# A change to a kernel

A Trainium2 kernel in Tile for eight cores. Each change is traced through the code before it is run; then its result is given, and at the end why.

## The inputs

From the reference program:

~~~python
D_MODEL = 1024
BATCH = 1
SEQ = 256
DEPTH = 1
HEAD_DIM = 64
FOX_HEADS = 6
DIL_CONFIGS = ((128, 1), (512, 4), (2048, 16))
DIL_HEADS_PER_GROUP = 2
DIL_GROUPS = len(DIL_CONFIGS)
DIL_HEADS = DIL_HEADS_PER_GROUP * DIL_GROUPS
MEM_HEADS = 4
MEM_LEN = 256
FOX_W = FOX_HEADS * HEAD_DIM
DIL_W = DIL_HEADS * HEAD_DIM
MEM_W = MEM_HEADS * HEAD_DIM
N_BRANCHES = 3
QBLK = 128
DBLK = 128
T5_BUCKETS = 32
T5_MAX_EXACT = T5_BUCKETS // 2
T5_MAX_DISTANCE = 2048
N_EXPERTS = 32
TOP_K = 4
D_FF_EXPERT = D_MODEL
SWIGLU_LIMIT = 7.0
SWIGLU_ALPHA = 1.702
EBLK = 128
LN_EPS = 1e-5
DEEPNORM_ALPHA = (2 * DEPTH) ** 0.25
DEEPNORM_BETA = (8 * DEPTH) ** -0.25
OFF_FOX_QKV = 0
OFF_FOX_F = OFF_FOX_QKV + 3 * FOX_W
OFF_DIL_QKV = OFF_FOX_F + FOX_HEADS
OFF_MEM_Q = OFF_DIL_QKV + 3 * DIL_W
OFF_GATES = OFF_MEM_Q + MEM_W
D_IN = OFF_GATES + N_BRANCHES * D_MODEL
kernel_name = 'hybrid_fox_dilated_mem_moe_block'
~~~

The reference program's inputs, by name, type and shape, before any split over the cores:

~~~text
x: bfloat16 [1, 256, 1024]
mem: bfloat16 [1, 256, 1024]
w_in: bfloat16 [1, 1024, 5638]
b_fgate: bfloat16 [1, 6]
t5_bias: bfloat16 [32, 6]
w_mem_kv: bfloat16 [1, 1024, 512]
w_br_fox: bfloat16 [1, 384, 1024]
w_br_dil: bfloat16 [1, 384, 1024]
w_br_mem: bfloat16 [1, 256, 1024]
w_out: bfloat16 [1, 1024, 1024]
ln1_g: bfloat16 [1, 1024]
ln1_b: bfloat16 [1, 1024]
w_router: bfloat16 [1, 1024, 32]
b_router: bfloat16 [1, 32]
w_exp_in: bfloat16 [1, 32, 1024, 2048]
b_exp_in: bfloat16 [1, 32, 2048]
w_exp_out: bfloat16 [1, 32, 1024, 1024]
b_exp_out: bfloat16 [1, 32, 1024]
ln2_g: bfloat16 [1, 1024]
ln2_b: bfloat16 [1, 1024]
~~~

## The kernel

This version passes the check below. Lines that stand in the diff are not repeated here, as marked.

~~~python
import math
import numpy as np
import ml_dtypes
from concourse import bass, mybir
BF = mybir.dt.bfloat16
F32 = mybir.dt.float32
ALU = mybir.AluOpType
ACT = mybir.ActivationFunctionType
AX = mybir.AxisListType
GROUPS = [list(range(8))]
NEG = -1.0e30
ALPHA = 2.0 ** 0.25
C = 64
AXES = ("core_a", "core_b", "hbm")
def input_shard_spec():
    return {
        "w_br_fox": (None, None, AXES),
        "w_br_dil": (None, None, AXES),
        "w_br_mem": (None, None, AXES),
        "w_out": (None, AXES, None),
        "w_exp_in": (None, AXES, None, None),
        "b_exp_in": (None, AXES, None),
        "w_exp_out": (None, AXES, None, None),
        "b_exp_out": (None, AXES, None),
    }
def _bucket(dist):
    d = np.asarray(dist, dtype=np.int32)
    nf = np.maximum(d, 16).astype(np.float32)
    large = 16 + (np.log(nf / np.float32(16)) / np.float32(math.log(2048 / 16)) * np.float32(16)).astype(np.int32)
    large = np.minimum(large, 31)
    return np.where(d < 16, d, large)
def _bias_tables():
    t = np.zeros((8, 33, 512), np.float32)
    i = np.arange(512)
    d = 255 - i
    for c in range(8):
        if c < 3:
            ok = d >= 0
        elif c < 6:
            dil = (1, 4, 16)[c - 3]
            ok = (d >= 0) & (d % dil == 0) & (d // dil <= 128)
            b = _bucket(np.clip(d, 0, None))
            for k in range(512):
                if ok[k]:
                    t[c, b[k], k] = 1.0
        else:
            ok = np.ones(512, bool)
        t[c, 32] = np.where(ok, 0.0, NEG)
    return t.astype(ml_dtypes.bfloat16)
def _consts():
    p = np.arange(128)
    ident = np.eye(128, dtype=np.float32)
    cols = [ident]
    cols.append(-(p[:, None] <= p[None, :]).astype(np.float32))
    cols.append((p[:, None] < p[None, :]).astype(np.float32))
    cols.append(ident[::-1])
    selz = np.zeros((128, 240), np.float32)
    selz[p, 112 + p % 16] = 1.0
    cols.append(selz)
    ct = (p // 64) * 16 + p % 16
    cols.append((ct[:, None] == ct[None, :]).astype(np.float32) / 1024.0)
    qs = np.zeros((128, 128), np.float32)
    for q in range(4):
        qs[q] = ((p // 16) % 4 == q)
    cols.append(qs)
    cols.append(np.tile(np.arange(1, C + 1, dtype=np.float32)[None], (128, 1)))
    return np.concatenate(cols, axis=1).astype(ml_dtypes.bfloat16)
def _percore():
    f = np.zeros((8, 128, 256), np.float32)
    for c in range(8):
        for t in range(16):
            f[c, 16 * c + t, 112 + t] = 1.0
        f[c, :, 240] = 1.0 if c < 3 else 0.0
        f[c, :, 241] = 1.0 if 3 <= c < 6 else 0.0
    return f.astype(ml_dtypes.bfloat16)
def kernel(tc, ins, outs):
    nc = tc.nc
    ET = mybir.EngineType
    with tc.manual_schedule(engines={ET.SP, ET.PE}):
        _body(tc, ins, outs)
def _body(tc, ins, outs):
    nc = tc.nc
    v, s, g, pe, sp = nc.vector, nc.scalar, nc.gpsimd, nc.tensor, nc.sync
    out = outs[0]
    x = ins["x"][0]
    mem = ins["mem"][0]
    w_in = ins["w_in"][0]
    w_mem = ins["w_mem_kv"][0]
    cst_d = nc.inline_tensor(_consts(), name="cst_tab")
    pc_d = nc.inline_tensor(_percore(), name="pc_tab")
    oht_d = nc.inline_tensor(_bias_tables(), name="oht_tab")
    NCST = cst_d.shape[1]
    per = tc.alloc_tile_pool(name="per", bufs=1)
    ex0 = tc.alloc_tile_pool(name="ex0", bufs=1)
# ... lines 95 to 102 stand in the diff
            tc.add_manual_dep(i.ins, big[-depth].ins.name,
                              mybir.DependencyInfo(mybir.DependencyClass.Sync, mybir.DependencyReason.DATA),
                              reason="bound the DMA backlog")
        big.append(i)
    def W(val, lo, hi):
        return nc.s_assert_within(val, lo, hi, skip_runtime_bounds_check_because="bounded by core index")
    x_sb = att.tile([128, 2, 1024], BF, name="x_sb")
    srct = att.tile([128, 2, 1024], BF, name="srct")
    cst = per.tile([128, NCST], BF, name="cst")
    xr = x.rearrange("(c p) d -> p c d", p=128)
    mr = mem.rearrange("(c p) d -> p c d", p=128)
    s.dma_start(out=cst[:], in_=cst_d[:, :])
    bound(sp.dma_start(out=x_sb[:], in_=xr), 5)
    ident = cst[:, 0:128]
    ntri = cst[:, 128:256]
    ustr = cst[:, 256:384]
    flip = cst[:, 384:512]
    selz = cst[:, 512:752]
    Lb = cst[:, 752:880]
    qsel = cst[0:4, 880:1008]
    iota1 = cst[:, 1008:1008 + C]
    pid = sp.partition_id()
    is3 = (pid >= 3)
    is6 = (pid >= 6)
    oht = att.tile([33, 512], BF, name="oht")
    tab = att.tile([33, 2], BF, name="tab")
    pc = att.tile([128, 256], BF, name="pc")
    wf = att.tile([128, 8, 2], BF, name="wf")
    bfg = att.tile([1, 2], BF, name="bfg")
    wq = att.tile([128, 8, 128], BF, name="wq")
    wk = att.tile([128, 8, 128], BF, name="wk")
    wv = att.tile([128, 8, 128], BF, name="wv")
# ... lines 135 to 141 stand in the diff
    lt6 = sp.snap(1 - is6)
    ge6 = sp.snap(is6 * 1)
    toff = W(sp.snap((pid - 3) * 2 * is3 * (1 - is6)), 0, 4)
    foff = W(sp.snap(1152 + pid * 2 * (1 - is3)), 1152, 1156)
# ... lines 146 to 179 stand in the diff
    w1v = ins["w_exp_in"][0]
    w2v = ins["w_exp_out"][0]
    def load_expert(pool, e):
        w1 = pool.tile([128, 8, 2048], BF, name=f"w1_{e}", tag=f"w1_{e % 3}")
        w2 = pool.tile([128, 8, 1024], BF, name=f"w2_{e}", tag=f"w2_{e % 3}")
        kk = 4 if e == 3 else 2
        dep = 3 if e == 3 else 4
        for nn in (0, 2, 1, 3):
            for k0 in range(0, 8, kk):
# ... lines 189 to 197 stand in the diff
    Wt[1] = load_expert(ex0, 1)
    LG = att.tile([128, 8, 8], F32, name="LG")
    OTA = att.tile([128, 8, 256], BF, name="OTA")
# ... lines 201 to 207 stand in the diff
        return cc.remote_dma_broadcast_einops(dst, srct_, remote_sem=S[i], **kw)
# ... lines 209 to 240 stand in the diff
        s.mul(hi[:], p_[:], scale)
        v.scalar_tensor_tensor(lo[:], in0=p_[:], scalar=scale, in1=hi[:], op0=ALU.mult, op1=ALU.subtract)
        return hi, lo
    p_ = ps([128, 256])
# ... lines 245 to 277 stand in the diff
                p_ = psc[h * 2 + hf]
# ... lines 279 to 294 stand in the diff
    for h in range(2):
        for hf in range(2):
            pe.matmul(psc[h * 2 + hf][:], lhsT=flip, rhs=B[:, h, 128 - 128 * hf:384 - 128 * hf], start=False, stop=False, skip_group_check=True)
    for hf in range(2):
        qs = slice(hf * 128, (hf + 1) * 128)
        for j, (qq, kk) in enumerate(((ql, kh_), (qh, kl), (qh, kh_))):
# ... lines 301 to 310 stand in the diff
    for i in range(4):
        if i % 2 == 0:
            v.tensor_scalar(Pb[:, i, :], P32[:, i, :], rden[:, i:i + 1], None, op0=ALU.mult)
        else:
            s.mul(Pb[:, i, :], P32[:, i, :], rden[:, i:i + 1])
    PT = att.tile([128, 2, 2, 256], BF, name="PT")
    oT = att.tile([128, 256], BF, name="oT")
    po = ps([128, 256])
    for h in range(2):
        p_ = ps([128, 2, 256], BF)
        for kc in range(2):
            for hf in range(2):
                pe.transpose(p_[:, kc, hf * 128:(hf + 1) * 128], Pb[:, h * 2 + hf, kc * 128:(kc + 1) * 128], ident)
        if h == 0:
            v.tensor_copy(PT[:, h], p_[:])
        else:
            s.copy(PT[:, h], p_[:])
    for h in range(2):
        for kc in range(2):
            pe.matmul(po[h * 64:(h + 1) * 64, :], lhsT=vv[:, kc, h * 64:(h + 1) * 64], rhs=PT[:, h, kc, :], start=kc == 0, stop=kc == 1)
    v.tensor_copy(oT[:], po[:])
    inc1 = send(1, OTA[:], oT[:], repeat="R p f -> S p R f")
    cc.wait_inc(S[0], inc0, acquire=[LG[:]])
    cc.wait_inc(S[1], inc1, acquire=[OTA[:]])
    gt = att.tile([128, 3, 256], F32, name="gt")
    for b in range(3):
        p_ = ps([128, 256])
# ... lines 338 to 361 stand in the diff
    v.tensor_tensor(M[:], in0=M[:], in1=LGv[:, 5, :, 0], op=ALU.min)
    dd = att.tile([128, 3, 4], F32, name="dd")
    v.tensor_sub(dd[:], M[:].unsqueeze(1).to_broadcast([128, 3, 4]), LGv[:, 3:6, :, 0])
    s.activation(dd[:], dd[:], ACT.Exp)
    v.tensor_mul(dd[:], dd[:], LGv[:, 3:6, :, 1])
    v.tensor_add(M[:], dd[:, 0, :], dd[:, 1, :])
    v.tensor_add(M[:], M[:], dd[:, 2, :])
    v.reciprocal(M[:], M[:])
    v.tensor_mul(dd[:], dd[:], M[:].unsqueeze(1).to_broadcast([128, 3, 4]))
    wb = att.tile([128, 3, 2, 2, 64], BF, name="wb")
    ddv = dd[:].rearrange("p g (h c) -> p g c h", h=2)
    for hf in range(2):
        v.tensor_copy(wb[:, :, hf], ddv[:, :, hf, :].unsqueeze(3).to_broadcast([128, 3, 2, 64]))
    WB = [ps([128, 2, 256], tag="c") for _ in range(2)]
    for gi in range(3):
        for hf in range(2):
            pe.matmul(WB[gi // 2][:, gi % 2, hf * 128:(hf + 1) * 128], lhsT=wb[:, gi, hf].rearrange("p h f -> p (h f)"), rhs=ident,
                      start=True, stop=True)
    OTs = att.tile([128, 3, 256], BF, name="OTs")
    for gi in range(3):
        v.tensor_tensor(OTs[:, gi, :], in0=OTA[:, 3 + gi, :], in1=WB[gi // 2][:, gi % 2, :], op=ALU.mult)
    tb = att.tile([128, 3, 256], F32, name="tb")
    for b, (r0, r1) in ((0, (0, 3)), (2, (6, 8)), (1, (3, 6))):
        p_ = ps([128, 256])
        for r_ in range(r0, r1):
            pe.matmul(p_[:], lhsT=wbr[:, r_, :], rhs=OTs[:, r_ - 3, :] if b == 1 else OTA[:, r_, :], start=r_ == r0, stop=r_ == r1 - 1)
        v.scalar_tensor_tensor(tb[:, b, :], in0=gt[:, b, :], scalar=1.0, in1=p_[:], op0=ALU.add, op1=ALU.mult)
    mg = att.tile([128, 256], BF, name="mg")
    v.tensor_add(tb[:, 0, :], tb[:, 0, :], tb[:, 2, :])
    v.tensor_add(mg[:], tb[:, 0, :], tb[:, 1, :])
    yp = att.tile([128, 2, 1024], BF, name="yp", tag="P32")
    for ch in range(2):
        for n in range(2):
            p_ = ps([128, 512])
            pe.matmul(p_[:], lhsT=mg[:, ch * 128:(ch + 1) * 128], rhs=wo[:, n * 512:(n + 1) * 512], start=True, stop=True)
            if n == 0:
                v.tensor_scalar(yp[:, ch, n * 512:(n + 1) * 512], p_[:], 0.5 / ALPHA, None, op0=ALU.mult)
# ... lines 399 to 464 stand in the diff
    v.scalar_tensor_tensor(gx[:, 32:64], in0=ee[:], scalar=sm[:], in1=gx[:, 0:32], op0=ALU.mult, op1=ALU.subtract)
    cc.wait_inc(S[3], inc, acquire=[H[:]])
    xchg(4, GA[:], gx[:], repeat="R (c t) f -> S (R t) c f", sizes={"c": 2})
    att.release()
    ex2 = tc.alloc_tile_pool(name="ex2", bufs=1, reuse_waits="tile")
    mo = tc.alloc_tile_pool(name="mo", bufs=1, reuse_waits="tile")
    Wt[2] = load_expert(ex2, 2)
    pid_v = v.partition_id()
    onesb = mo.tile([128, 128], BF, name="onesb")
    v.memset(onesb[:], 1.0)
    G4 = mo.tile([128, 2, 4], F32, name="G4")
    v.tensor_tensor(G4[:], in0=GA[:, :, bass.ds(pid_v * 4, 4)], in1=GA[:, :, bass.ds(pid_v * 4 + 32, 4)], op=ALU.add)
    mk = mo.tile([128, 2, 4], BF, name="mk")
    v.tensor_scalar(mk[:], G4[:], 0.0, None, op0=ALU.is_gt)
    pp = ps([128, 2, 4])
    pe.matmul(pp[:, 0, :], lhsT=ustr, rhs=mk[:, 0, :], start=True, stop=True)
    pe.matmul(pp[:, 1, :], lhsT=onesb[:], rhs=mk[:, 0, :], start=True, stop=False)
    pe.matmul(pp[:, 1, :], lhsT=ustr, rhs=mk[:, 1, :], start=False, stop=True)
    pm = mo.tile([128, 2, 4], F32, name="pm")
    v.scalar_tensor_tensor(pm[:], in0=pp[:], scalar=1.0, in1=mk[:], op0=ALU.add, op1=ALU.mult)
    D = mo.tile([128, 2, 4, C], BF, name="D")
    GD = mo.tile([128, 2, 4, 2, C], BF, name="GD")
    for ch in range(2):
        v.tensor_tensor(D[:, ch], in0=iota1.unsqueeze(1).to_broadcast([128, 4, C]),
                        in1=pm[:, ch, :].unsqueeze(2).to_broadcast([128, 4, C]), op=ALU.is_equal)
    xg = mo.tile([128, 4, 8, C], BF, name="xg")
    for ch in range(2):
        for dup in range(2):
            g.tensor_tensor(GD[:, ch, :, dup, :], in0=D[:, ch], in1=G4[:, ch, :].unsqueeze(2).to_broadcast([128, 4, C]), op=ALU.mult)
    g4b = mo.tile([128, 2, 4], BF, name="g4b")
    v.tensor_copy(g4b[:], G4[:])
    actb = mo.tile([128, 4, 8, C], BF, name="actb")
    Y = mo.tile([128, 4, 1024], BF, name="Y")
    GT = mo.tile([128, 4, 256], BF, name="GT")
    G4T = mo.tile([128, 256], BF, name="G4T")
    v.memset(G4T[:], 0.0)
    acc = [[None, None], [None, None]]
    yp2 = mo.tile([128, 2, 1024], BF, name="yp2")
    def combine(n, e):
        for ch in range(2):
            pe.matmul(acc[n][ch][:], lhsT=GT[:, e, ch * 128:(ch + 1) * 128], rhs=Y[:, e, n * 512:(n + 1) * 512],
                      start=False, stop=e == 3, skip_group_check=True)
    for e in range(4):
        if e == 3:
            Wt[3] = load_expert(ex0, 3)
        w1, w2 = Wt[e]
        for kq in range(2):
            p_ = ps([128, 4, C])
            for k4 in range(4):
                k = kq * 4 + k4
                for ch in range(2):
                    pe.matmul(p_[:, k4, :], lhsT=H[:, ch, k * 128:(k + 1) * 128], rhs=D[:, ch, e, :], start=ch == 0, stop=ch == 1)
            if kq == 0:
                v.tensor_copy(xg[:, e, 0:4, :], p_[:])
            else:
                s.copy(xg[:, e, 4:8, :], p_[:])
        for half in range(2):
            pg = ps([128, 4, C])
            pl_ = ps([128, 4, C])
            for dst, m0 in ((pg, half * 4), (pl_, half * 4 + 8)):
                for mi in range(4):
                    mm = m0 + mi
                    pe.matmul(dst[:, mi, :], lhsT=b1[:, mm * 128:(mm + 1) * 128], rhs=ident[:, e:e + 1].to_broadcast([128, C]),
                              start=True, stop=False)
                    for k in range(8):
                        pe.matmul(dst[:, mi, :], lhsT=w1[:, k, mm * 128:(mm + 1) * 128], rhs=xg[:, e, k, :],
                                  start=False, stop=k == 7)
            gg = mo.tile([128, 4 * C], F32, name="gg", tag="gg", bufs=2)
            ll = mo.tile([128, 4 * C], F32, name="ll", tag="ll", bufs=2)
            th = mo.tile([128, 4 * C], F32, name="th", tag="th", bufs=2)
            v.tensor_scalar(gg[:], pg[:].rearrange("p a c -> p (a c)"), 7.0, 0.5, op0=ALU.min, op1=ALU.mult)
            s.activation(th[:], gg[:], ACT.Tanh, scale=1.702)
            v.tensor_scalar(ll[:], pl_[:].rearrange("p a c -> p (a c)"), 7.0, -7.0, op0=ALU.min, op1=ALU.max)
            v.scalar_tensor_tensor(th[:], in0=th[:], scalar=1.0, in1=gg[:], op0=ALU.add, op1=ALU.mult)
            v.scalar_tensor_tensor(actb[:, e, half * 4:half * 4 + 4, :].rearrange("p a c -> p (a c)"), in0=ll[:], scalar=1.0, in1=th[:],
                                   op0=ALU.add, op1=ALU.mult)
        if e == 0:
            p_ = ps([128, 4, 256], BF)
            for e_ in range(4):
                for ch in range(2):
                    pe.transpose(p_[:, e_, ch * 128:(ch + 1) * 128], GD[:, ch, e_].rearrange("p d c -> p (d c)"), ident)
            v.tensor_copy(GT[:, 0:2], p_[:, 0:2])
            s.copy(GT[:, 2:4], p_[:, 2:4])
            p_ = ps([4, 256], BF)
            for ch in range(2):
                pe.transpose(p_[:, ch * 128:(ch + 1) * 128], g4b[:, ch, :], ident)
            v.tensor_copy(G4T[0:4, :], p_[:])
        if e == 0:
            for n in range(2):
                for ch in range(2):
                    acc[n][ch] = ps([128, 512], tag="c")
# ... lines 556 to 569 stand in the diff
                s.copy(Y[:, e, n * 512:(n + 1) * 512], py[:])
            if e == 3:
                combine(n, e)
                v.tensor_scalar(yp2[:, 0, n * 512:(n + 1) * 512], acc[n][0][:], 1.0 / ALPHA, None, op0=ALU.mult)
                s.mul(yp2[:, 1, n * 512:(n + 1) * 512], acc[n][1][:], 1.0 / ALPHA)
                xchg(5 + n, YR[:, :, n * 512:(n + 1) * 512], yp2[:, :, n * 512:(n + 1) * 512],
                     rearrange="R (S t) c f -> S (R t) c f", sizes={"t": 16})
# ... lines 577 to 599 stand in the diff
    psA.release()
    ex0.release()
    per.release()
~~~

## The check

Each version is built for the chip and then run in the instruction-level simulator with its race detector on. The run must end, and the outputs must be finite and agree with the reference within bounds. A version can fail by a data race, a semaphore race, a deadlock, NaN or inf, wrong values, a read of memory that it has not written, or a refusal by the build. The simulator fills memory that was never written with NaN and refuses most reads of bytes that still belong to an earlier tile. Tile gives a tile its slot at its first write; tiles of one tag take their slots in the order in which the code first writes them, while other ready work may be reordered; a deadlock over slots is found when the kernel is built. The race detector takes semaphore waits and drains, with what follows from them, as order. Queue order serves between TensorE's matmuls and transposes, except in the row-tile case below; on another engine it does not order a compute instruction's write after an earlier compute instruction's read, whatever the distance. It also counts as data races, when nothing orders them, two engines on one PSUM bank and 32-partition quadrant, reads included; two matmuls from different row tiles of one tiling mode into one bank and quadrant; and two Pool instructions in which different Q7 cores both read or both write the same 16 partitions, the cores being counted from each operand's start partition. A wait on an engine's compute instruction covers its earlier compute instructions. Most reads of SBUF or PSUM bytes last written under another tensor's name are refused, padding included.

## Change 1, to the kernel above

~~~diff
--- before.py
+++ after.py
@@ -95,8 +95,8 @@
     att = tc.alloc_tile_pool(name="att", bufs=1)
     psA = tc.alloc_tile_pool(name="psA", bufs=1, space=bass.MemoryType.PSUM)
     drm = tc.alloc_tile_pool(name="drm", bufs=1, space=bass.MemoryType.DRAM)
-    def ps(shape, dt=F32, tag="b"):
-        return psA.tile(shape, dt, tag=tag, bufs=4, name=tag)
+    def ps(shape, dt=F32, tag="b", bufs=None):
+        return psA.tile(shape, dt, tag=tag, bufs={"b": 3, "c": 4, "w": 1}[tag], name=tag)
     big = []
     def bound(i, depth):
         if len(big) >= depth:
@@ -135,7 +135,24 @@
     wg = att.tile([128, 8, 3, 128], BF, name="wg")
     wbr = att.tile([128, 8, 128], BF, name="wbr")
     wo = att.tile([128, 1024], BF, name="wo")
+    B = att.tile([128, 2, 384], BF, name="B")
+    vec = att.tile([2, 512], BF, name="vec")
+    vd = drm.tile([2, 512], BF, name="vd")
+    vdap = vd[:]
+    br = per.tile([128, 32], BF, name="br")
+    b1 = per.tile([128, 2048], BF, name="b1")
+    b2 = per.tile([128, 1024], BF, name="b2")
     v.memset(tab[:], 1.0)
+    v.memset(oht[:], 0.0)
+    v.memset(wf[:], 0.0)
+    g.memset(srct[:], 0.0)
+    g.memset(B[:], 0.0)
+    v.memset(br[:], 0.0)
+    v.memset(b1[:], 0.0)
+    v.memset(b2[:], 0.0)
+    ldum = per.tile([128, 1], F32, name="ldum")
+    v.memset(ldum[:], 1.0)
+    s.activation(ldum[:], ldum[:], ACT.Ln)
     qoff = W(sp.snap(pid * 128 + is3 * (1158 - 384) + is6 * (2310 - 1158 - 384)), 0, 2438)
     koff = W(sp.snap(qoff * (1 - is6)), 0, 1414)
     moff = W(sp.snap((pid - 6) * is6 * 128), 0, 128)
@@ -146,34 +163,66 @@
     boff = W(sp.snap(pid * 2 * (1 - is3)), 0, 4)
     def kp(ap):
         return ap.rearrange("(k p) n -> p k n", p=128)
-    sp.dma_start(out=oht[:], in_=oht_d[bass.ds(pid, 1), :, :].rearrange("o p n -> (o p) n"))
+    def after(i, j):
+        tc.add_manual_dep(i.ins, j.ins.name, mybir.DependencyInfo(mybir.DependencyClass.Sync, mybir.DependencyReason.DATA),
+                          reason="waits for the load of the other branch")
+    def on6(dst, sr):
+        return sp.dma_start(out=dst, in_=sr, cond=(ge6 != 0))
+    def on0(dst, sr, a_):
+        b_ = sp.dma_start(out=dst, in_=sr, cond=(lt6 != 0))
+        tc.declare_no_dep(b_.ins, a_.ins, reason="one of the two runs")
+        bound(b_, 4)
+    sp.dma_start(out=oht[:], in_=oht_d[bass.ds(pid, 1), :, :].rearrange("o p n -> (o p) n"), cond=(lt6 != 0))
     sp.dma_start(out=tab[0:32, :], in_=ins["t5_bias"][:, bass.ds(toff, 2)])
-    bound(sp.dma_start(out=wq[:], in_=kp(w_in[:, bass.ds(qoff, 128)])), 5)
-    sp.dma_start(out=wf[:], in_=kp(w_in[:, bass.ds(foff, 2)]))
+    bound(sp.dma_start(out=wq[:], in_=kp(w_in[:, bass.ds(qoff, 128)])), 4)
+    sp.dma_start(out=wf[:], in_=kp(w_in[:, bass.ds(foff, 2)]), cond=(lt6 != 0))
     sp.dma_start(out=bfg[:], in_=ins["b_fgate"][:, bass.ds(boff, 2)])
+    bound(sp.dma_start(out=srct[:], in_=mr, cond=(ge6 != 0)), 4)
+    wka = on6(wk[:], kp(w_mem[:, bass.ds(moff, 128)]))
+    wva = on6(wv[:], kp(w_mem[:, bass.ds(moff + 256, 128)]))
+    on0(wk[:], kp(w_in[:, bass.ds(koff + 384, 128)]), wka)
+    XS = att.tile([128, 2, 8, 256], BF, name="XS")
+    xT = XS[:, 0]
+    selp = pe.snap(pe.partition_id() >= 6)
+    selp = W(selp, 0, 1)
+    sTk = [XS[:, bass.ds(selp, 1), k, :].rearrange("p o n -> p (o n)") for k in range(8)]
+    def transp(dst, sr):
+        for q in range(2):
+            p_ = ps([128, 4, 256], BF)
+            for kk in range(4):
+                for ch in range(2):
+                    pe.transpose(p_[:, kk, ch * 128:(ch + 1) * 128], sr[:, ch, (q * 4 + kk) * 128:(q * 4 + kk + 1) * 128], ident)
+            if q == 0:
+                v.tensor_copy(dst[:, q * 4:q * 4 + 4, :], p_[:])
+            else:
+                s.copy(dst[:, q * 4:q * 4 + 4, :], p_[:])
+    ones = att.tile([128, 128], BF, name="ones")
+    v.memset(ones[:], 1.0)
+    nones = att.tile([128, 128], BF, name="nones")
+    v.memset(nones[:], -1.0)
+    def warm(n):
+        for _ in range(n):
+            pw = ps([128, 256], tag="w", bufs=1)
+            pe.matmul(pw[:], lhsT=ident, rhs=cst[:, 0:256], start=True, stop=True)
+    transp(XS[:, 0], x_sb)
+    pt = ps([2, 512], tag="c")
+    pe.matmul(pt[:], lhsT=tab[:], rhs=oht[:], start=True, stop=True)
+    v.tensor_copy(vec[:], pt[:])
+    sp.dma_start(out=vd[:], in_=vec[:])
+    on0(wv[:], kp(w_in[:, bass.ds(koff + 768, 128)]), wva)
     sp.dma_start(out=pc[:], in_=pc_d[bass.ds(pid, 1), :, :].rearrange("o p n -> (o p) n"))
-    sp.dma_start(out=srct[:], in_=mr, cond=(ge6 != 0))
-    bound(sp.dma_start(out=srct[:], in_=xr, cond=(lt6 != 0)), 5)
-    sp.dma_start(out=wk[:], in_=kp(w_mem[:, bass.ds(moff, 128)]), cond=(ge6 != 0))
-    bound(sp.dma_start(out=wk[:], in_=kp(w_in[:, bass.ds(koff + 384, 128)]), cond=(lt6 != 0)), 5)
-    sp.dma_start(out=wv[:], in_=kp(w_mem[:, bass.ds(moff + 256, 128)]), cond=(ge6 != 0))
-    bound(sp.dma_start(out=wv[:], in_=kp(w_in[:, bass.ds(koff + 768, 128)]), cond=(lt6 != 0)), 5)
     for b in range(3):
-        bound(sp.dma_start(out=wg[:, :, b, :], in_=kp(w_in[:, bass.ds(pid * 128 + 2566 + b * 1024, 128)])), 5)
+        bound(sp.dma_start(out=wg[:, :, b, :], in_=kp(w_in[:, bass.ds(pid * 128 + 2566 + b * 1024, 128)])), 4)
+        if b == 0:
+            sp.dma_start(out=B[:], in_=bass.AP(vdap.tensor, vdap.offset, [[1, 128], [512, 2], [1, 384]]), cond=(lt6 != 0))
     for nm_, h0, nh in (("w_br_fox", 0, 3), ("w_br_dil", 3, 3), ("w_br_mem", 6, 2)):
         bound(sp.dma_start(out=wbr[:, h0:h0 + nh, :], in_=ins[nm_][0].rearrange("(h p) n -> p h n", p=128)), 5)
     bound(sp.dma_start(out=wo[:], in_=ins["w_out"][0]), 5)
     lnq = per.tile([4, 4, 256], BF, name="lnq")
     for i, nm_ in enumerate(("ln1_g", "ln1_b", "ln2_g", "ln2_b")):
         g.dma_start(out=lnq[:, i, :], in_=ins[nm_][0].rearrange("(q f) -> q f", q=4))
-    wr = per.tile([128, 8, 32], BF, name="wr")
-    g.dma_start(out=wr[:], in_=kp(ins["w_router"][0]))
-    br = per.tile([128, 32], BF, name="br")
-    b1 = per.tile([128, 2048], BF, name="b1")
-    b2 = per.tile([128, 1024], BF, name="b2")
-    g.memset(br[:], 0.0)
-    g.memset(b1[:], 0.0)
-    g.memset(b2[:], 0.0)
+    wr = per.tile([128, 4, 64], BF, name="wr")
+    g.dma_start(out=wr[:], in_=ins["w_router"][0].rearrange("(q p j) n -> p q (j n)", q=4, j=2))
     g.dma_start(out=br[0:1, :], in_=ins["b_router"][:, :])
     g.dma_start(out=b1[0:4, :], in_=ins["b_exp_in"][0])
     g.dma_start(out=b2[0:4, :], in_=ins["b_exp_out"][0])
@@ -189,9 +238,11 @@
                 bound(sp.dma_start(out=w1[:, k0:k0 + kk, nn * 512:(nn + 1) * 512],
                                    in_=kp(w1v[e, k0 * 128:(k0 + kk) * 128, nn * 512:(nn + 1) * 512])), dep)
         for n in range(2):
-            for k0 in range(0, 8, kk):
+            k0 = 0
+            for kk in ((4, 2, 1, 1) if e == 3 and n == 1 else (4, 4) if e == 3 else (2, 2, 2, 2)):
                 bound(sp.dma_start(out=w2[:, k0:k0 + kk, n * 512:(n + 1) * 512],
                                    in_=kp(w2v[e, k0 * 128:(k0 + kk) * 128, n * 512:(n + 1) * 512])), dep)
+                k0 += kk
         return w1, w2
     Wt = {}
     Wt[0] = load_expert(ex0, 0)
@@ -201,7 +252,7 @@
     YR = per.tile([128, 2, 1024], BF, name="YR")
     H = per.tile([128, 2, 1024], BF, name="H")
     GA = per.tile([128, 2, 64], BF, name="GA")
-    cctx = tc.collective(replica_groups=GROUPS, shared_outs=[LG[:], OTA[:], YR[:], H[:], GA[:]], sems=9)
+    cctx = tc.collective(replica_groups=GROUPS, shared_outs=[LG[:], OTA[:], YR[:], H[:], GA[:]], sems=11)
     cc = cctx.__enter__()
     S = cc.sems
     def send(i, dst, srct_, **kw):
@@ -209,32 +260,6 @@
     def xchg(i, dst, srct_, **kw):
         inc = send(i, dst, srct_, **kw)
         cc.wait_inc(S[i], inc, acquire=[dst])
-    xT = att.tile([128, 8, 256], BF, name="xT")
-    sT = att.tile([128, 8, 256], BF, name="sT")
-    def transp(dst, sr):
-        for q in range(2):
-            p_ = ps([128, 4, 256], BF)
-            for kk in range(4):
-                for ch in range(2):
-                    pe.transpose(p_[:, kk, ch * 128:(ch + 1) * 128], sr[:, ch, (q * 4 + kk) * 128:(q * 4 + kk + 1) * 128], ident)
-            if q == 0:
-                v.tensor_copy(dst[:, q * 4:q * 4 + 4, :], p_[:])
-            else:
-                s.copy(dst[:, q * 4:q * 4 + 4, :], p_[:])
-    ones = att.tile([128, 128], BF, name="ones")
-    v.memset(ones[:], 1.0)
-    nones = att.tile([128, 128], BF, name="nones")
-    v.memset(nones[:], -1.0)
-    transp(xT, x_sb)
-    pt = ps([2, 512], tag="c")
-    pe.matmul(pt[:], lhsT=tab[:], rhs=oht[:], start=True, stop=True)
-    vec = att.tile([2, 512], BF, name="vec")
-    v.tensor_copy(vec[:], pt[:])
-    vd = drm.tile([2, 512], BF, name="vd")
-    g.dma_start(out=vd[:], in_=vec[:])
-    B = att.tile([128, 2, 384], BF, name="B")
-    vdap = vd[:]
-    g.dma_start(out=B[:], in_=bass.AP(vdap.tensor, vdap.offset, [[1, 128], [512, 2], [1, 384]]))
     def hilo(name, p_, scale):
         hi = att.tile([128, 256], BF, name=name + "h")
         lo = att.tile([128, 256], BF, name=name + "l")
@@ -245,33 +270,39 @@
     for k in range(8):
         pe.matmul(p_[:], lhsT=wq[:, k, :], rhs=xT[:, k, :], start=k == 0, stop=k == 7)
     qh, ql = hilo("q", p_, 0.125)
-    p_ = ps([128, 2, 2])
+    pf = ps([128, 2, 2])
     for ch in range(2):
         for k in range(8):
-            pe.matmul(p_[:, ch, :], lhsT=xT[:, k, ch * 128:(ch + 1) * 128], rhs=wf[:, k, :], start=k == 0, stop=False)
-        pe.matmul(p_[:, ch, :], lhsT=ones[0:1, :], rhs=bfg[:], start=False, stop=True)
+            pe.matmul(pf[:, ch, :], lhsT=xT[:, k, ch * 128:(ch + 1) * 128], rhs=wf[:, k, :], start=k == 0, stop=False)
+        pe.matmul(pf[:, ch, :], lhsT=ones[0:1, :], rhs=bfg[:], start=False, stop=True)
+    transp(XS[:, 1], srct)
     fz = att.tile([128, 4], F32, name="fz")
-    v.tensor_copy(fz[:], p_[:].rearrange("p a b -> p (a b)"))
+    v.tensor_copy(fz[:], pf[:].rearrange("p a b -> p (a b)"))
+    fa = att.tile([128, 4], F32, name="fa")
+    fe = att.tile([128, 4], F32, name="fe")
+    v.tensor_scalar(fa[:], fz[:], -1.0, None, op0=ALU.mult)
+    v.tensor_tensor(fa[:], in0=fa[:], in1=fz[:], op=ALU.min)
+    s.activation(fe[:], fa[:], ACT.Exp)
+    s.activation(fa[:], fe[:], ACT.Ln, bias=1.0)
     flg = att.tile([128, 2], F32, name="flg")
     v.tensor_copy(flg[:], pc[:, 240:242])
-    fa = att.tile([128, 4], F32, name="fa")
-    fe = att.tile([128, 4], F32, name="fe")
-    s.activation(fa[:], fz[:], ACT.Abs)
-    s.activation(fe[:], fa[:], ACT.Exp, scale=-1.0)
-    s.activation(fa[:], fe[:], ACT.Ln, bias=1.0)
     lf = att.tile([128, 4], F32, name="lf")
     v.scalar_tensor_tensor(lf[:], in0=fz[:], scalar=0.0, in1=fa[:], op0=ALU.min, op1=ALU.subtract)
     v.tensor_scalar(lf[:], lf[:], flg[:, 0:1], None, op0=ALU.mult)
-    lfs = att.tile([128, 3, 4], BF, name="lfs")
-    for i in range(3):
-        v.tensor_copy(lfs[:, i, :], lf[:])
-        if i < 2:
-            v.tensor_sub(lf[:], lf[:], lfs[:, i, :])
-    lfb = att.tile([128, 12, 128], BF, name="lfb")
-    v.tensor_copy(lfb[:], lfs[:].rearrange("p a b -> p (a b)").unsqueeze(2).to_broadcast([128, 12, 128]))
+    lfs = att.tile([128, 2, 4], BF, name="lfs")
+    lfb = att.tile([128, 8, 128], BF, name="lfb")
+    v.tensor_copy(lfs[:, 0, :], lf[:])
+    s.copy(lfb[:, 0:4], lfs[:, 0, :].unsqueeze(2).to_broadcast([128, 4, 128]))
+    v.tensor_sub(lfs[:, 1, :], lf[:], lfs[:, 0, :])
+    v.tensor_copy(lfb[:, 4:8], lfs[:, 1, :].unsqueeze(2).to_broadcast([128, 4, 128]))
     psc = [ps([128, 256], tag="c") for _ in range(4)]
-    transp(sT, srct)
-    for i in range(3):
+    pk = ps([128, 256])
+    for k in range(8):
+        mm_ = pe.matmul(pk[:], lhsT=wk[:, k, :], rhs=sTk[k], start=k == 0, stop=k == 7)
+        if k == 0:
+            after(mm_, wka)
+    kh_, kl = hilo("k", pk, 1.0)
+    for i in range(2):
         for h in range(2):
             l0, l1 = lfb[:, i * 4 + h, :], lfb[:, i * 4 + 2 + h, :]
             for hf in range(2):
@@ -279,16 +310,6 @@
                 pe.matmul(p_[:, 0:128], lhsT=l0, rhs=ntri, start=i == 0, stop=False, skip_group_check=True)
                 pe.matmul(p_[:, 128:256], lhsT=l0, rhs=nones[:], start=False, stop=False, skip_group_check=True)
                 pe.matmul(p_[:, 128:256], lhsT=l1, rhs=ntri, start=False, stop=False, skip_group_check=True)
-    pk = ps([128, 256])
-    for k in range(8):
-        pe.matmul(pk[:], lhsT=wk[:, k, :], rhs=sT[:, k, :], start=k == 0, stop=k == 7)
-    kh_, kl = hilo("k", pk, 1.0)
-    pv = ps([128, 2, 128])
-    for ch in range(2):
-        for k in range(8):
-            pe.matmul(pv[:, ch, :], lhsT=sT[:, k, ch * 128:(ch + 1) * 128], rhs=wv[:, k, :], start=k == 0, stop=k == 7)
-    vv = att.tile([128, 2, 128], BF, name="vv")
-    v.tensor_copy(vv[:], pv[:])
     st = att.tile([128, 8], F32, name="st")
     stv = st[:].rearrange("p (i two) -> p i two", two=2)
     P32 = att.tile([128, 4, 256], F32, name="P32")
@@ -301,10 +322,18 @@
             for h in range(2):
                 hs = slice(h * 64, (h + 1) * 64)
                 pe.matmul(psc[h * 2 + hf][:], lhsT=qq[hs, qs], rhs=kk[hs, :], start=False, stop=j == 2, skip_group_check=True)
+    pv = ps([128, 2, 128])
+    for ch in range(2):
+        for k in range(8):
+            mm_ = pe.matmul(pv[:, ch, :], lhsT=sTk[k][:, ch * 128:(ch + 1) * 128], rhs=wv[:, k, :], start=k == 0, stop=k == 7)
+            if ch == 0 and k == 0:
+                after(mm_, wva)
+    vv = att.tile([128, 2, 128], BF, name="vv")
     for i in (0, 2, 1, 3):
         v.reduce_max(stv[:, i, 0:1], psc[i][:], axis=AX.X, negate=True)
         s.activation(P32[:, i, :], psc[i][:], ACT.Exp, bias=stv[:, i, 0:1], accum_out=stv[:, i, 1:2])
     inc0 = send(0, LG[:], st[:], repeat="R p f -> S p R f")
+    v.tensor_copy(vv[:], pv[:])
     rden = att.tile([128, 4], F32, name="rden")
     v.reciprocal(rden[:], stv[:, :, 1])
     Pb = att.tile([128, 4, 256], BF, name="Pb")
@@ -338,24 +367,6 @@
         for k in range(8):
             pe.matmul(p_[:], lhsT=wg[:, k, b, :], rhs=xT[:, k, :], start=k == 0, stop=k == 7)
         s.activation(gt[:, b, :], p_[:], ACT.Tanh, scale=0.5)
-    lnp = per.tile([128, 4, 256], BF, name="lnp")
-    for i in range(2):
-        p_ = ps([128, 2, 256])
-        pe.matmul(p_[:], lhsT=qsel, rhs=lnq[:, i * 2:i * 2 + 2, :], start=True, stop=True)
-        s.copy(lnp[:, i * 2:i * 2 + 2, :], p_[:])
-    pr1 = ps([128, 256])
-    for j in range(8):
-        pe.matmul(pr1[:], lhsT=pc[:, 112 - 16 * j:240 - 16 * j], rhs=x_sb[:, j // 4, (j % 4) * 256:(j % 4 + 1) * 256],
-                  start=j == 0, stop=False, skip_group_check=True)
-    L32 = per.tile([128, 128], F32, name="L32")
-    v.tensor_copy(L32[:], Lb)
-    nL32 = per.tile([128, 128], F32, name="nL32")
-    v.tensor_scalar(nL32[:], Lb, -1.0, None, op0=ALU.mult)
-    mhalf = per.tile([128, 1], F32, name="mhalf")
-    v.memset(mhalf[:], -0.5)
-    epsr = per.tile([128, 3], F32, name="epsr")
-    v.memset(epsr[:], 0.0)
-    v.memset(epsr[:, 1:2], 256.0 * 1e-5 / (ALPHA * ALPHA))
     LGv = LG[:].rearrange("p r (i two) -> p r i two", two=2)
     M = att.tile([128, 4], F32, name="M")
     v.tensor_tensor(M[:], in0=LGv[:, 3, :, 0], in1=LGv[:, 4, :, 0], op=ALU.min)
@@ -399,66 +410,86 @@
             else:
                 s.mul(yp[:, ch, n * 512:(n + 1) * 512], p_[:], 0.5 / ALPHA)
     xchg(2, YR[:], yp[:], rearrange="R (S t) c f -> S (R t) c f", sizes={"t": 16})
-    def ln_stats_start(i):
-        p_ = ps([128, 3])
+    lnp = per.tile([128, 4, 256], BF, name="lnp")
+    for i in range(2):
+        p_ = ps([128, 2, 256])
+        pe.matmul(p_[:], lhsT=qsel, rhs=lnq[:, i * 2:i * 2 + 2, :], start=True, stop=True)
+        s.copy(lnp[:, i * 2:i * 2 + 2, :], p_[:])
+    pr1 = [ps([128, 128], tag="c") for _ in range(2)]
+    for j in range(8):
+        for z in range(2):
+            pe.matmul(pr1[z][:], lhsT=pc[:, 112 - 16 * j:240 - 16 * j], rhs=x_sb[:, j // 4, (j % 4) * 256 + z * 128:(j % 4) * 256 + z * 128 + 128],
+                      start=j == 0, stop=False, skip_group_check=True)
+    L32 = per.tile([128, 128], F32, name="L32")
+    v.tensor_copy(L32[:], Lb)
+    mhalf = per.tile([128, 1], F32, name="mhalf")
+    v.memset(mhalf[:], -0.5)
+    epsr = per.tile([128, 2], F32, name="epsr")
+    v.memset(epsr[:], 0.0)
+    v.memset(epsr[:, 1:2], 256.0 * 1e-5 / (ALPHA * ALPHA))
+    def ln_stats_start():
+        p_ = ps([128, 2], tag="c")
         pe.matmul(p_[:], lhsT=L32[:], rhs=epsr[:], start=True, stop=False, skip_group_check=True)
         return p_
-    def layer_norm(i, pr, pst):
-        st2 = per.tile([128, 2], F32, name="st2", tag="st2", bufs=2)
-        sq = per.tile([128, 256], F32, name="sq", tag="sq")
+    def layer_norm(i, pr, pst, outt):
+        st2 = per.tile([128, 2, 2], F32, name="st2", tag="st2", bufs=2)
+        sq = per.tile([128, 2, 128], F32, name="sq", tag="sq")
         mvs = per.tile([128, 2], F32, name="mvs", tag="mvs", bufs=2)
         hpre = per.tile([128, 256], F32, name="hpre", tag="hpre")
-        s.activation(sq[:], pr[:], ACT.Square, accum_out=st2[:, 1:2])
-        v.reduce_sum(st2[:, 0:1], pr[:], axis=AX.X)
-        pe.matmul(pst[:, 2:3], lhsT=nL32[:], rhs=st2[:, 0:1], start=False, stop=False, skip_group_check=True)
-        pe.matmul(pst[:, 0:2], lhsT=L32[:], rhs=st2[:], start=False, stop=True, skip_group_check=True)
-        mean = per.tile([128, 3], F32, name="mean", tag="mean", bufs=2)
+        for z in range(2):
+            s.activation(sq[:, z], pr[z][:], ACT.Square, accum_out=st2[:, z, 1:2])
+            v.reduce_sum(st2[:, 1 - z, 0:1], pr[1 - z][:], axis=AX.X)
+        for z in range(2):
+            pe.matmul(pst[:], lhsT=L32[:], rhs=st2[:, z], start=False, stop=z == 1, skip_group_check=True)
+        mean = per.tile([128, 2], F32, name="mean", tag="mean", bufs=2)
         v.tensor_copy(mean[:], pst[:])
-        v.scalar_tensor_tensor(mvs[:, 0:1], in0=mean[:, 0:1], scalar=mean[:, 2:3], in1=mean[:, 1:2], op0=ALU.mult, op1=ALU.add)
+        v.scalar_tensor_tensor(mvs[:, 0:1], in0=mean[:, 0:1], scalar=mean[:, 0:1], in1=mean[:, 1:2], op0=ALU.mult, op1=ALU.subtract, reverse1=True)
         g.tensor_tensor(mvs[:, 1:2], in0=mvs[:, 0:1], in1=mhalf[:], op=ALU.pow)
-        v.scalar_tensor_tensor(hpre[:], in0=pr[:], scalar=mean[:, 0:1], in1=lnp[:, 2 * i, :], op0=ALU.subtract, op1=ALU.mult)
+        for z in range(2):
+            zz = slice(z * 128, (z + 1) * 128)
+            v.scalar_tensor_tensor(hpre[:, zz], in0=pr[z][:], scalar=mean[:, 0:1], in1=lnp[:, 2 * i, zz], op0=ALU.subtract, op1=ALU.mult)
+        v.scalar_tensor_tensor(outt, in0=hpre[:], scalar=mvs[:, 1:2], in1=lnp[:, 2 * i + 1, :], op0=ALU.mult, op1=ALU.add)
         return hpre, mvs[:, 1:2]
-    pst1 = ln_stats_start(0)
+    pst1 = ln_stats_start()
     for j in range(8):
-        pe.matmul(pr1[:], lhsT=selz[:, 112 - 16 * j:240 - 16 * j], rhs=YR[:, j // 4, (j % 4) * 256:(j % 4 + 1) * 256],
-                  start=False, stop=j == 7, skip_group_check=True)
-    hpre, rstd = layer_norm(0, pr1, pst1)
+        for z in range(2):
+            pe.matmul(pr1[z][:], lhsT=selz[:, 112 - 16 * j:240 - 16 * j], rhs=YR[:, j // 4, (j % 4) * 256 + z * 128:(j % 4) * 256 + z * 128 + 128],
+                      start=False, stop=j == 7, skip_group_check=True)
     hp = per.tile([128, 256], BF, name="hp")
     hlo = per.tile([128, 256], BF, name="hlo")
     h32 = per.tile([128, 256], F32, name="h32")
-    v.scalar_tensor_tensor(hp[:], in0=hpre[:], scalar=rstd, in1=lnp[:, 1, :], op0=ALU.mult, op1=ALU.add)
+    hpre, rstd = layer_norm(0, pr1, pst1, hp[:])
     inc = 0
     for c in range(2):
         inc += send(3, H[:, c, :], hp[c * 64:(c + 1) * 64, :], repeat="R (q t) f -> S (R t) (q f)", sizes={"t": 16})
     v.scalar_tensor_tensor(h32[:], in0=hpre[:], scalar=rstd, in1=lnp[:, 1, :], op0=ALU.mult, op1=ALU.add)
     v.tensor_sub(hlo[:], h32[:], hp[:])
-    pT = ps([128, 4, 128], BF)
+    pT = [ps([128, 2, 128], BF) for _ in range(2)]
     for i, hh in enumerate((hp, hlo)):
         for j in range(2):
-            pe.transpose(pT[:, i * 2 + j, :], hh[:, j * 128:(j + 1) * 128], ident)
+            pe.transpose(pT[i][:, j, :], hh[:, j::2], ident)
     hT = per.tile([128, 4, 128], BF, name="hT")
-    for i in range(4):
-        o_ = hT[:, i, :].rearrange("p (q c t) -> p q c t", c=2, q=4)
-        i_ = pT[:, i, :].rearrange("p (c q t) -> p q c t", c=2, q=4)
-        if i % 2 == 0:
-            v.tensor_copy(o_, i_)
-        else:
-            s.copy(o_, i_)
+    for i in range(2):
+        for j in range(2):
+            o_ = hT[:, i * 2 + j, :].rearrange("p (q c t) -> p q c t", c=2, q=4)
+            i_ = pT[i][:, j, :].rearrange("p (c q t) -> p q c t", c=2, q=4)
+            if i == 0:
+                v.tensor_copy(o_, i_)
+            else:
+                s.copy(o_, i_)
     pl = ps([32, 32])
     pe.matmul(pl[:], lhsT=ones[:, 0:32], rhs=br[:], start=True, stop=False)
     for i in range(2):
         for k in range(8):
-            pe.matmul(pl[:], lhsT=hT[:, i * 2 + k % 2, (k // 2) * 32:(k // 2) * 32 + 32], rhs=wr[:, k, :], start=False, stop=i == 1 and k == 7)
+            pe.matmul(pl[:], lhsT=hT[:, i * 2 + k % 2, (k // 2) * 32:(k // 2) * 32 + 32], rhs=wr[:, k // 2, (k % 2) * 32:(k % 2) * 32 + 32], start=False, stop=i == 1 and k == 7)
     m8 = per.tile([32, 8], F32, name="m8")
-    lg = per.tile([32, 32], F32, name="lg")
-    v.tensor_copy(lg[:], pl[:])
-    v.max(m8[:], lg[:])
+    v.max(m8[:], pl[:])
     nm1 = per.tile([32, 1], F32, name="nm1")
     v.tensor_scalar(nm1[:], m8[:, 0:1], -1.0, None, op0=ALU.mult)
     ee = per.tile([32, 32], F32, name="ee")
-    s.activation(ee[:], lg[:], ACT.Exp, bias=nm1[:])
+    s.activation(ee[:], pl[:], ACT.Exp, bias=nm1[:])
     sm = per.tile([32, 1], F32, name="sm")
-    v.scalar_tensor_tensor(ee[:], in0=lg[:], scalar=m8[:, 3:4], in1=ee[:], op0=ALU.is_ge, op1=ALU.mult, accum_out=sm[:])
+    v.scalar_tensor_tensor(ee[:], in0=pl[:], scalar=m8[:, 3:4], in1=ee[:], op0=ALU.is_ge, op1=ALU.mult, accum_out=sm[:])
     v.reciprocal(sm[:], sm[:])
     gx = per.tile([32, 64], BF, name="gx")
     v.tensor_scalar(gx[:, 0:32], ee[:], sm[:], None, op0=ALU.mult)
@@ -556,14 +587,23 @@
                     pe.matmul(acc[n][ch][:], lhsT=G4T[:, ch * 128:(ch + 1) * 128], rhs=b2[:, n * 512:(n + 1) * 512],
                               start=True, stop=False, skip_group_check=True)
         for n in range(2):
-            py = ps([128, 512])
+            if e < 3:
+                py = ps([128, 512], tag="w" if n == 0 else "b")
+                pys = [py[:, 0:256], py[:, 256:512]]
+            else:
+                pys = [ps([128, 256], tag="w")[:], ps([128, 256])[:]]
             for k in range(8):
                 p0 = (k % 2) * C
-                pe.matmul(py[p0:p0 + C, :], lhsT=actb[:, e, k, :], rhs=w2[:, k, n * 512:(n + 1) * 512], start=k < 2, stop=k >= 6,
-                          skip_group_check=True)
+                if e < 3:
+                    pe.matmul(py[p0:p0 + C, :], lhsT=actb[:, e, k, :], rhs=w2[:, k, n * 512:(n + 1) * 512], start=k < 2, stop=k >= 6,
+                              skip_group_check=True)
+                else:
+                    for z in range(2):
+                        pe.matmul(pys[z][p0:p0 + C, :], lhsT=actb[:, e, k, :], rhs=w2[:, k, n * 512 + z * 256:n * 512 + z * 256 + 256],
+                                  start=k < 2, stop=k >= 6, skip_group_check=True)
             if e == 3:
-                v.tensor_copy(Y[:, e, n * 512:n * 512 + 256], py[:, 0:256])
-                s.copy(Y[:, e, n * 512 + 256:(n + 1) * 512], py[:, 256:512])
+                v.tensor_copy(Y[:, e, n * 512:n * 512 + 256], pys[0])
+                s.copy(Y[:, e, n * 512 + 256:(n + 1) * 512], pys[1])
             elif n == 0:
                 v.tensor_copy(Y[:, e, n * 512:(n + 1) * 512], py[:])
             else:
@@ -577,23 +617,30 @@
         if e < 3:
             for n in range(2):
                 combine(n, e)
-    pr2 = ps([128, 256])
-    pst2 = ln_stats_start(1)
-    pe.matmul(pr2[:], lhsT=ident, rhs=hp[:], start=True, stop=False, skip_group_check=True)
-    pe.matmul(pr2[:], lhsT=ident, rhs=hlo[:], start=False, stop=False, skip_group_check=True)
+    pr2 = [ps([128, 128]) for _ in range(2)]
+    for i, hh in enumerate((hp, hlo)):
+        for z in range(2):
+            pe.matmul(pr2[z][:], lhsT=ident, rhs=hh[:, z * 128:(z + 1) * 128], start=i == 0, stop=False, skip_group_check=True)
     order = [j for j in range(8) if j % 4 < 2] + [j for j in range(8) if j % 4 >= 2]
     for i, j in enumerate(order):
-        pe.matmul(pr2[:], lhsT=selz[:, 112 - 16 * j:240 - 16 * j], rhs=YR[:, j // 4, (j % 4) * 256:(j % 4 + 1) * 256],
-                  start=False, stop=i == 7, skip_group_check=True)
-    hpre, rstd = layer_norm(1, pr2, pst2)
+        for z in range(2):
+            pe.matmul(pr2[z][:], lhsT=selz[:, 112 - 16 * j:240 - 16 * j], rhs=YR[:, j // 4, (j % 4) * 256 + z * 128:(j % 4) * 256 + z * 128 + 128],
+                      start=False, stop=i == 7, skip_group_check=True)
+    pst2 = ln_stats_start()
     fo = mo.tile([128, 256], BF, name="fo")
-    v.scalar_tensor_tensor(fo[:], in0=hpre[:], scalar=rstd, in1=lnp[:, 3, :], op0=ALU.mult, op1=ALU.add)
-    incs = [send(7 + c, H[:, c, :], fo[c * 64:(c + 1) * 64, :], repeat="R (q t) f -> S (R t) (q f)", sizes={"t": 16}) for c in range(2)]
-    for c in range(2):
-        cc.wait_inc(S[7 + c], incs[c], acquire=[H[:, c, :]])
+    layer_norm(1, pr2, pst2, fo[:])
+    incs = []
+    for z in range(4):
+        c, u = z // 2, z % 2
+        incs.append(send(7 + z, H[:, c, u * 512:(u + 1) * 512], fo[c * 64 + u * 32:c * 64 + u * 32 + 32, :],
+                         repeat="R (q t) f -> S (R t) (q f)", sizes={"t": 16}))
+    for z in range(4):
+        c, u = z // 2, z % 2
+        cc.wait_inc(S[7 + z], incs[z], acquire=[H[:, c, u * 512:(u + 1) * 512]])
     cctx.__exit__(None, None, None)
-    for c in range(2):
-        sp.dma_start(out=out[0, c * 128:(c + 1) * 128, :], in_=H[:, c, :])
+    for z in range(4):
+        c, u = z // 2, z % 2
+        sp.dma_start(out=out[0, c * 128:(c + 1) * 128, u * 512:(u + 1) * 512], in_=H[:, c, u * 512:(u + 1) * 512])
     mo.release()
     ex2.release()
     drm.release()
~~~

### Trace

1. Hunks in order.
   - `ps`: PSUM tags become b=3, c=4, w=1.
   - Prologue: `B`, `vec`, `vd`, `br`, `b1`, `b2` move up; memsets are added on `oht`, `wf`, `srct`, `B`; `ldum` is new.
   - Loads: `on6`/`on0`/`after`, conditions on `oht`, `wf`, `srct`, `B`; `XS` replaces `xT` and `sT`; `wr` is relaid.
   - `load_expert`: the `w2` pieces change. Collective: 9 becomes 11 semaphores.
   - Forget gate: two terms instead of three, `lfb` 8 wide; `pk` and `pv` move.
   - `lnp` and `pr1` move after `xchg(2)`; layer norm is split over two banks; the router reads `pl` directly with strided transposes.
   - Experts: `py` uses tags w and b. The final send goes in four parts.

2. PSUM total: 3 + 4 + 1 = 8 banks of 2 KiB, and no tile exceeds 2 KiB (`[128, 4, 256]` bf16 and `[128, 512]` fp32 are each exactly 2 KiB). The `bufs` argument is ignored and `warm` is never called in the printed lines, so tag w first appears in the experts.

3. Can tag b with three slots lock? PE runs in program order.
   - First writes: transp(XS0) b0, b1; `p_` for q b2; `pf` b0; transp(XS1) b1, b2; `pk` b0.
   - b2 needs hilo q's reads; b0 needs the `fz` copy. Both depend only on matmuls already issued.
   - Next come `pv`, then the two `PT` transposes, then `po`, whose first write is the matmul after them. `pv` is freed by the `vv` copy, which waits on nothing later on PE.
   - Router: `pT[0]`, `pT[1]`, `pl` make three. Expert: the `xg` tile, `pg`, `pl_` rotate with evacuations between. No cycle appears.

4. Tag c: `pt`, psc0..3, WB0, WB1, pr1[0], pr1[1], pst1, four acc, pst2.
   - psc3 takes `pt`'s slot, freed by the `vec` copy.
   - pst1 is the fifth after WB0, which the `OTs` multiplies free before `mg`.
   - The acc tiles need pr1 and pst1 free; layer norm 1 ends before them.
   - pst2 needs one acc free; `v.tensor_scalar(yp2[:, 0, ...], acc[n][0][:]` frees acc[0][0] without needing pst2. Sound.

5. Do the unordered DMAs into `wk` race? `declare_no_dep(b_.ins, a_.ins` drops the order between the `ge6` and `lt6` copies, but exactly one of the two conditions holds per core, so only one writes. The reader sees `b_` as last writer, and `after(mm_, wka)` adds the other wait, in the argument order `bound` uses (waiter first). It sits on k=0; k=1..7 follow on the same PE queue behind that wait. For `wv` it sits on ch=0, k=0, likewise first. Covered.

6. Does SP stall for ever on `sp.dma_start(out=vd[:], in_=vec[:])`? It waits for `vec`, thus `pt`, thus `tab` and `oht`, and in PE order the XS0 transposes, thus `x_sb` and `cst`. Every one of those loads is issued earlier. `on0(wv...)` comes after, and PE reads `wv` only much later. The `B` load waits for the `vd` DMA through a semaphore Tile makes; the skill's DMA page says a queue alone would not order them, but Tile tracks this through `vd`'s tensor.

7. `B` source: p + 512h + j, maximum 127 + 512 + 383 = 1022, inside 1024 elements. On cores 6 and 7, `B` keeps the Pool memset's zero; the old table there was zero too (`ok` all ones). `oht` zero gives `pt` zero. `wf` zero gives finite `pf`, and `flg[:, 0:1]` zeroes `lf` there. `srct` on cores 0-5 is all zeros, written before the transposes read it. No unwritten read.

8. `XS`: `selp` is 0 or 1 on PE. Cores 0-5 read XS[:,0], the transposed x; cores 6-7 read XS[:,1], the transposed memory. `W(selp, 0, 1)` bounds the access to both halves, and both are written before `pk` in program order. The slice `[128, 1, 256]` rearranges to `[128, 256]`; lhsT slices of 128 columns are legal. How the tracker treats the register offset is not shown; `GA[:, :, bass.ds(pid_v * 4, 4)]` has the same form on another engine, with declared bounds supplied here.

9. Forget gate: fa = min(-z, z) = -|z|; exp then ln(1+e); min(z,0) minus that is log-sigmoid. `lfb` index i*4 + h and i*4 + 2 + h, for i=1 gives 4..7, the last of 8. Start occurs at i=0 for columns 0:128; columns 128:256 then find clear bits and overwrite, as the PSUM page states for one zero region per bank. Is the lost third term large? Two bf16 terms leave about 2^-17 of each value; 256 sums stay around 1e-3 at worst. Small.

10. Layer norm: z=0 has ACT on pr[0] and DVE on pr[1]; z=1 swaps; the banks differ, and Tile orders same-bank pairs. st2[:, z] holds sum and sum of squares of half z: z=0 writes [0,1] and [1,0], z=1 writes [1,1] and [0,0], so all four are written. Two matmuls add them onto the eps seed: four partitions times 256/1024 gives eps/alpha². Variance: mean*mean, then `op1=ALU.subtract, reverse1=True` gives in1 minus product, that is E[x²]+eps-mean². Read without reversal it would be negative and pow(-0.5) give NaN; the flag's name says reversal. The skill does not describe it.

11. Router: `hh[:, j::2]` puts feature q*256 + 2p + j on partition p; `wr` "(q p j) n -> p q (j n)" with rhs `wr[:, k // 2, (k % 2) * 32` uses q = k//2 and j = k%2, the same as lhsT `i * 2 + k % 2`. For k=7: q=3, j=1, columns 32:64. Agrees. `pT` banks are split so DVE takes i=0 and ACT i=1. `pl` readers run in the chain max, nm1, Exp, then the multiply, which needs `ee`; each takes one PSUM tensor input, as VectorE allows.

12. `w2` pieces: 4+2+1+1, 4+4, 2·4 all reach 8. For e=3, `pys` are two banks; k=0 and k=1 start in partitions 0-63 and 64-127, disjoint quadrants, so neither clears the other. DVE reads one bank, ACT the other. The single w slot for n=1 waits on the n=0 `Y` copy. No cycle.

13. Final send: S[7]..S[10], within 11. For z=3: fo[96:128], q=2, t=16, to H[:, 1, 512:1024]; R·t = 128, q·f = 512. Remote `H` is free of dispatch reads: `xchg(5 + n)` arrives only after each core's expert 3.

14. Space: XS equals xT plus sT; `lfb` shrinks by 1 KiB; `ldum` is tiny. `ones`, `pc`, `x_sb` are last read before `att.release()`. `lnp` is written before its first use.

15. Nothing found. The riskiest new access is the unordered pair of loads into `wk` and `wv`, closed by `after(mm_, wka)`, `after(mm_, wva)` and the opposite conditions. What remains open is builder acceptance of `reverse1`, `declare_no_dep` and the register-selected PE operand. The forecast is a pass.

Verdict before the run: it passes the check (chance of passing: 76 in 100).

### Result

The version passed the check.

## Why change 1 passed

A near version read memory that it had not written, or went out of bounds:

~~~text
concourse.bass_interp.WorkerFailure: Worker process crashed during simulation: 1 (exit code 1), 2 (exit code 1), 3 (exit code 1), 4 (exit code 1), 5 (exit code 1), 6 (exit code 1), 7 (exit code 1), 8 (exit code 1)
Worker 1 raised RuntimeError: Attempt to read data for sbuf tensor vec_129 (id: 21) accessed memory that's uninitialized
(The other workers' errors are in this exception's `raised`, and on stderr.)
~~~

From that version to this one (the hunks that bear on the fault; 3 others are left out):

~~~diff
--- before.py
+++ after.py
@@ -179,4 +182,31 @@
     wva = on6(wv[:], kp(w_mem[:, bass.ds(moff + 256, 128)]))
     on0(wk[:], kp(w_in[:, bass.ds(koff + 384, 128)]), wka)
+    XS = att.tile([128, 2, 8, 256], BF, name="XS")
+    xT = XS[:, 0]
+    selp = pe.snap(pe.partition_id() >= 6)
+    selp = W(selp, 0, 1)
+    sTk = [XS[:, bass.ds(selp, 1), k, :].rearrange("p o n -> p (o n)") for k in range(8)]
+    def transp(dst, sr):
+        for q in range(2):
+            p_ = ps([128, 4, 256], BF)
+            for kk in range(4):
+                for ch in range(2):
+                    pe.transpose(p_[:, kk, ch * 128:(ch + 1) * 128], sr[:, ch, (q * 4 + kk) * 128:(q * 4 + kk + 1) * 128], ident)
+            if q == 0:
+                v.tensor_copy(dst[:, q * 4:q * 4 + 4, :], p_[:])
+            else:
+                s.copy(dst[:, q * 4:q * 4 + 4, :], p_[:])
+    ones = att.tile([128, 128], BF, name="ones")
+    v.memset(ones[:], 1.0)
+    nones = att.tile([128, 128], BF, name="nones")
+    v.memset(nones[:], -1.0)
+    def warm(n):
+        for _ in range(n):
+            pw = ps([128, 256], tag="w", bufs=1)
+            pe.matmul(pw[:], lhsT=ident, rhs=cst[:, 0:256], start=True, stop=True)
+    transp(XS[:, 0], x_sb)
+    pt = ps([2, 512], tag="c")
+    pe.matmul(pt[:], lhsT=tab[:], rhs=oht[:], start=True, stop=True)
+    v.tensor_copy(vec[:], pt[:])
     sp.dma_start(out=vd[:], in_=vec[:])
     on0(wv[:], kp(w_in[:, bass.ds(koff + 768, 128)]), wva)
@@ -231,31 +261,4 @@
         inc = send(i, dst, srct_, **kw)
         cc.wait_inc(S[i], inc, acquire=[dst])
-    XS = att.tile([128, 2, 8, 256], BF, name="XS")
-    xT = XS[:, 0]
-    selp = pe.snap(pe.partition_id() >= 6)
-    selp = W(selp, 0, 1)
-    sTk = [XS[:, bass.ds(selp, 1), k, :].rearrange("p o n -> p (o n)") for k in range(8)]
-    def transp(dst, sr):
-        for q in range(2):
-            p_ = ps([128, 4, 256], BF)
-            for kk in range(4):
-                for ch in range(2):
-                    pe.transpose(p_[:, kk, ch * 128:(ch + 1) * 128], sr[:, ch, (q * 4 + kk) * 128:(q * 4 + kk + 1) * 128], ident)
-            if q == 0:
-                v.tensor_copy(dst[:, q * 4:q * 4 + 4, :], p_[:])
-            else:
-                s.copy(dst[:, q * 4:q * 4 + 4, :], p_[:])
-    ones = att.tile([128, 128], BF, name="ones")
-    v.memset(ones[:], 1.0)
-    nones = att.tile([128, 128], BF, name="nones")
-    v.memset(nones[:], -1.0)
-    def warm(n):
-        for _ in range(n):
-            pw = ps([128, 256], tag="w", bufs=1)
-            pe.matmul(pw[:], lhsT=ident, rhs=cst[:, 0:256], start=True, stop=True)
-    transp(XS[:, 0], x_sb)
-    pt = ps([2, 512], tag="c")
-    pe.matmul(pt[:], lhsT=tab[:], rhs=oht[:], start=True, stop=True)
-    v.tensor_copy(vec[:], pt[:])
     def hilo(name, p_, scale):
         hi = att.tile([128, 256], BF, name=name + "h")
~~~

The easiest place to break was the early `sp.dma_start(out=vd[:], in_=vec[:])`. The change moves the bias table's DRAM round trip up among the SP loads, so everything that produces `vec` had to move up with it.

In the passing version `transp(XS[:, 0], x_sb)`, the `pt` matmul and `v.tensor_copy(vec[:], pt[:])` all stand before that DMA. Tile therefore records a write of `vec` before the read and makes the DMA wait for it. `vec` has no memset, so this copy is its only writer.

The near version had the same DMA, but its producer block stood far below, after `xchg` was defined. SP is under `manual_schedule`, and when the DMA was traced no writer existed to wait for. The run stopped with `sbuf tensor vec_129` "accessed memory that's uninitialized". Worker 1's error names the tensor; the other workers' errors are not printed. The rule deciding the case, that unwritten bytes may as a rule not be read, comes from the check and the message.

The other three hunks are not printed, so it cannot be read here whether the near version had `after(mm_, wka)` and `after(mm_, wva)`. In the passing version, after `declare_no_dep`, they tie the first `pk` and `pv` matmuls to the `ge6` loads. The near version's run stopped on `vec`, so it does not show what leaving them out would do.

The trace in hindsight. The forecast was right. Step 6 came closest: it followed the `vd` DMA back through `vec`, `pt`, `tab` and `oht`, but asked only about a stall. It never stated that `v.tensor_copy(vec[:], pt[:])` precedes the DMA in the code, which is what the near version lacked. Step 15 ranked the `wk`/`wv` pair as riskiest instead.

Step 4 is false in "`pst1` is the fifth after WB0": `WB1`, `pr1[0]`, `pr1[1]`, `pst1` make it the fourth, which is why it reuses that slot.

Step 9's "around 1e-3 at worst" was a guess, since the size of `lf` is not printed. The pass settles the doubts left in steps 8, 10 and 15: `reverse1`, `declare_no_dep` and the register-selected PE operand were accepted, and the values agreed.

To carry over. When a DMA that reads an on-chip tile is moved earlier in Tile code, check that the write of that tile stands before it in the code: a write traced later gives the read nothing to wait for.
